# A change to a kernel

A Trainium2 kernel in raw Bass. Each change is traced through the code before it is run; then its result is given, and at the end why.

## The inputs

From the reference program:

~~~python
D_MODEL = 2048
BATCH = 1
SEQ = 256
DEPTH = 2
CHUNK = 64
GDN_HEADS = 8
GDN_HEAD_DIM = 128
GDN_WIDTH = GDN_HEADS * GDN_HEAD_DIM
GDN_CONV = 4
CONV_WIDTH = 1024
CONV_KERNEL = 31
ATT_HEADS = 8
ATT_KV_HEADS = 2
ATT_HEAD_DIM = 128
ATT_WIDTH = ATT_HEADS * ATT_HEAD_DIM
ATT_KV_WIDTH = ATT_KV_HEADS * ATT_HEAD_DIM
IDX_HEADS = 8
IDX_HEAD_DIM = 64
TOPK_MAX = 256
QBLOCK = 128
REL_BUCKETS = 32
REL_MAX_DIST = 128
N_BRANCH = 3
EPS = 1e-6
IN_SPLITS = (3 * GDN_WIDTH, GDN_WIDTH, GDN_HEADS, GDN_HEADS, 2 * CONV_WIDTH, CONV_WIDTH,
             ATT_WIDTH, ATT_KV_WIDTH, ATT_KV_WIDTH, ATT_WIDTH, IDX_HEADS * IDX_HEAD_DIM,
             IDX_HEAD_DIM, IDX_HEADS, N_BRANCH * D_MODEL)
N_IN = sum(IN_SPLITS)
kernel_name = 'hybrid_gdn_conformer_dsa_trunk'
_drawn_inputs = setup_inputs
def setup_inputs(seed: int = 0) -> dict:
    key = jax.random.key(seed)
    ks = jax.random.split(key, 24)
    d = D_MODEL
    def nrm(k, shape, scale):
        return jax.random.normal(k, shape, jnp.float32) * scale
    return {
        'x': nrm(ks[0], (BATCH, SEQ, d), 1.0),
        'c': nrm(ks[1], (BATCH, d), 1.0),
        'rel_bias': nrm(ks[2], (REL_BUCKETS, ATT_HEADS), 0.5),
        'w_ada': nrm(ks[3], (DEPTH, d, 3 * d), 0.5 * d ** -0.5),
        'b_ada': nrm(ks[4], (DEPTH, 3 * d), 0.02),
        'norm_g': 1.0 + nrm(ks[5], (DEPTH, d), 0.02),
        'w_in': nrm(ks[6], (DEPTH, d, N_IN), d ** -0.5),
        'b_gate': nrm(ks[7], (DEPTH, N_BRANCH * d), 0.02),
        'conv_a_w': nrm(ks[8], (DEPTH, GDN_CONV, 3 * GDN_WIDTH), GDN_CONV ** -0.5),
        'a_log': jnp.log(jax.random.uniform(ks[9], (DEPTH, GDN_HEADS), jnp.float32, 1.0, 16.0)),
        'dt_bias': -4.0 + nrm(ks[10], (DEPTH, GDN_HEADS), 0.5),
        'gdn_norm_g': 1.0 + nrm(ks[11], (DEPTH, GDN_HEAD_DIM), 0.02),
        'w_proj_a': nrm(ks[12], (DEPTH, GDN_WIDTH, d), GDN_WIDTH ** -0.5),
        'conv_b_w': nrm(ks[13], (DEPTH, CONV_KERNEL, CONV_WIDTH), CONV_KERNEL ** -0.5),
        'conv_b_b': nrm(ks[14], (DEPTH, CONV_WIDTH), 0.02),
        'ln_b_g': 1.0 + nrm(ks[15], (DEPTH, CONV_WIDTH), 0.02),
        'ln_b_b': nrm(ks[16], (DEPTH, CONV_WIDTH), 0.02),
        'w_proj_b': nrm(ks[17], (DEPTH, CONV_WIDTH, d), CONV_WIDTH ** -0.5),
        'q_norm_g': 1.0 + nrm(ks[18], (DEPTH, ATT_HEAD_DIM), 0.02),
        'k_norm_g': 1.0 + nrm(ks[19], (DEPTH, ATT_HEAD_DIM), 0.02),
        'w_proj_c': nrm(ks[20], (DEPTH, ATT_WIDTH, d), ATT_WIDTH ** -0.5),
        'w_out': nrm(ks[21], (DEPTH, d, d), d ** -0.5),
    }
def setup_inputs(seed=0):
    import zlib
    import numpy as np
    out = dict(_drawn_inputs(seed))
    spreads = {}
    factors = {'rel_bias': 4.21,
     'b_ada': 3.475,
     'norm_g': 7.317,
     'b_gate': 8.0,
     'gdn_norm_g': 8.0,
     'conv_b_b': 8.0,
     'ln_b_g': 8.0,
     'ln_b_b': 8.0,
     'q_norm_g': 8.0,
     'k_norm_g': 8.0}
    for name, (base, spread) in spreads.items():
        noise = np.random.default_rng([zlib.crc32(name.encode()), seed]).standard_normal(out[name].shape)
        drawn = base * np.exp(spread * noise) if base else spread * noise
        out[name] = jnp.asarray(drawn.astype(out[name].dtype))
    for name, factor in factors.items():
        out[name] = (out[name] * factor).astype(out[name].dtype)
    return out
~~~

## The kernel

This version passes the check below. Parts that the changes do not touch are left out, as marked.

~~~python
from contextlib import ExitStack
import math
import numpy as np
import concourse.bass as bass
from concourse import mybir
F32 = mybir.dt.float32
F32R = mybir.dt.float32r
ALU = mybir.AluOpType
ACT = mybir.ActivationFunctionType
AX = mybir.AxisListType
P = 128
D = 2048
T = 256
DEPTH = 2
KT = D // P
HEADS = 8
CHUNK = 64
NCH = T // CHUNK
TT = T // P
TAPS_A = 4
TAPS_B = 31
CW = 1024
CT = CW // P
KVH = 2
IH, IDIM = 8, 64
# ... lines 26 to 38 left out
MISC = IDIM + 3 * HEADS
# ... lines 40 to 44 left out
G_IN = KT // HK
# ... lines 46 to 67 left out
    def put(name, v, at=0):
# ... lines 69 to 94 left out
def trunk(nc, xt, cvec, rel_bias, w_ada, w_in, w_pa, w_pb, w_pc, w_out, params, consts, hot, out):
    ctx = ExitStack()
    with ctx:
        base = 16512
        def sb(name, kb, shape, dt=F32, off=0):
            return nc.alloc_sbuf_tensor_at(name, [P] + list(shape), dt, offset=base + int(kb * 1024) + off)
# ... lines 101 to 139 left out
        yh = sb("yh", 114, [CT, T], F32R)
        yl = sb("yl", 122, [CT, T], F32R)
# ... lines 142 to 145 left out
        pad = TAPS_B - 1
        upad = sb("upad", 170, [CT, pad + T])
# ... lines 148 to 155 left out
        sqk = sb("sqk", 146, [10, T])
        probs = sb("probs", 154, [HEADS, T])
        rl = sb("rl", 162, [HEADS, T])
        pt = sb("pt", 162, [TT, HEADS, P])
        oc = sb("oc", 170, [CT, T])
        mraw = sb("mraw", 187, [KT, MISC])
        mh = sb("mh", 187, [KT, MISC], F32R, KT * MISC * 4)
        ml = sb("ml", 187, [KT, MISC], F32R, 2 * KT * MISC * 4)
        mrow = sb("mrow", 205, [T])
        glt = sb("glt", 162, [4, T])
        cacc = sb("cacc", 192, [4, T])
# ... lines 167 to 172 stand in the diff
        vb = sb("vb", 193, [2, TT, P])
        kbg = sb("kbg", 195, [2, TT, P])
        nn = sb("nn", 197, [4, P])
        tm = sb("tm", 199, [4, P])
        um = sb("um", 201, [4, P])
        xm = sb("xm", 203, [4, P])
# ... lines 179 to 196 left out
        ps = nc.alloc_psum_tensor("ps", [P, 8, 512], F32)
        pb = [ps[:, 4 + n, :] for n in range(4)]
# ... lines 199 to 201 left out
        def sem(name):
            if name not in sems:
                sems[name] = ctx.enter_context(nc.semaphore(name))
            return sems[name]
        def c_(name, at=0, n=None):
            o, s = CON[name]
            return con[:, o + at:o + at + (n or s)]
        ident, ones = c_("ident"), c_("ones")
        def p_(layer, name, at=0, n=None):
# ... lines 211 to 215 left out
        gemm_free = [sem("gemm_free0"), sem("gemm_free1")]
# ... lines 217 to 223 left out
        SHIFT, SCALE, GATING = 0, 1, 2
        TURN = G_IN + G_PR
        UNIT_A, UNIT_W = 4, 3
# ... lines 227 to 230 left out
        def turn_units(layer, br, last):
            if br == "b":
                part = (layer, GATING, UNIT_A) if not last else (layer + 1, SHIFT, 0)
            elif br == "a":
                part = (layer + 1, SHIFT, UNIT_A) if not last else (layer + 1, SCALE, 0)
# ... lines 236 to 247 left out
        def _(sp):
# ... lines 249 to 252 left out
            sp.dma_start(xs[:], xt.rearrange("p (k t) -> p k t", t=T)).then_inc(sem("x_landed"), 16)
            sp.dma_start(par[:], params).then_inc(sem("par_landed"), 16)
            for part in (SHIFT, SCALE):
                with sp.Fori(0, KT // 4) as j:
                    for s in range(4):
                        sp.wait_ge(sem("ada_used"), j * 4 + (part * KT + s + 1))
                        sp.sem_inc(sem("load_issued"), 1)
                        sp.dma_start(adaw[s][:], w_ada[0, bass.ds((j * 4 + s) * P, P), part * D:(part + 1) * D]
                                     ).then_inc(ada_landed[s], 16)
            def store(layer):
                dst = out if layer == DEPTH - 1 else x1
                for j in range(4):
                    sp.wait_ge(sem("x_done"), 4 * layer + j + 1)
                    sp.dma_start(dst.rearrange("p (k t) -> p k t", t=T)[:, 4 * j:4 * j + 4], xs[:, 4 * j:4 * j + 4]
                                 ).then_inc(sem(f"stored{j}"), 16)
                for j in range(4):
                    sp.wait_ge(sem(f"stored{j}"), 16 * (layer + 1))
            for layer in range(DEPTH):
                h0 = layer * HCL
                def stream(src, col, k0, hc, slot):
                    sp.wait_ge(sem("raw_free"), hc + 1)
                    sp.sem_inc(sem("load_issued"), 1)
                    sp.dma_start(raw[:, slot], src[layer, :, k0:k0 + HK, bass.ds(col, GW)]
                                 ).then_inc(raw_landed[slot], 16)
                def group(src, col, hc, n=G_IN, unit=None):
                    for j in range(n):
                        stream(src, col, j * HK, hc + j, j % RING)
                        if unit and j % 4 == 1:
                            unit(j // 4)
                def mod_load(l, part, kt, u, s):
                    sp.wait_ge(sem("mod_used"), u + 1)
                    sp.sem_inc(sem("load_issued"), 1)
                    sp.dma_start(modw[s][:], w_ada[l, bass.ds(kt * P, P), part * D:(part + 1) * D]
                                 ).then_inc(mod_landed[s], 16)
# ... lines 287 to 293 left out
                for name, n in (("qc", 2), ("kc", 1), ("qi", 1)):
                    for g in range(n):
                        group(wi, COL[name] + g * GW, hc)
                        hc += G_IN
                        if name == "qc" and g == 0:
                            if layer == 0:
                                sp.wait_ge(sem("ada_used"), 4 + 2 * KT)
# ... lines 301 to 306 left out
                    if name == "qc":
                        if layer > 0:
                            sp.wait_ge(sem("w_used"), h0 - 4 * G_IN + RING)
                        else:
                            for n in range(2):
                                sp.wait_ge(sem(f"skew{n}"), 16 * HEADS // 2)
                        for qb in range(2):
# ... lines 314 to 317 left out
                            sp.dma_start(dst.rearrange("p (h k) -> p h k", h=HEADS), src
                                         ).then_inc(sem("bias_landed"), 16)
                for name, n in (("qkv", 6), ("zc", 2)):
                    with sp.Fori(0, n) as i:
                        group(wi, i * GW + COL[name], i * G_IN + hc)
                    hc += n * G_IN
                passes = mod_units(layer)
                for br in "cba":
                    if br == "b":
                        with sp.Fori(0, 2) as i:
# ... lines 328 to 336 stand in the diff
                    def turn(i, last):
                        plan = turn_units(layer, br, last) if br != "c" else None
                        unit = unit2 = None
                        if plan:
# ... lines 341 to 356 stand in the diff
                sp.dma_start(xs[:], src.rearrange("p (k t) -> p k t", t=T)).then_inc(sem("x_landed"), 16)
                for i in range(4):
                    unit = None
                    if layer < DEPTH - 1:
                        def unit(n):
                            for m in ((0, 1), (2,))[n]:
                                kt = UNIT_A + UNIT_W * i + m
                                mod_load(layer + 1, SCALE, kt, passes[2] + kt, kt % 2)
                    group(wo, i * GW, i * G_IN + hc, unit=unit)
# ... lines 366 to 370 left out
        def _(pool):
            for n in range(RING):
                pool.sem_inc(sem("raw_free"), 1)
# ... lines 374 to 376 left out
            with pool.Fori(0, DEPTH * HCL // RING) as i:
                for s in range(RING):
# ... lines 379 to 382 left out
                    pool.sem_inc(sem("raw_free"), 1)
        @block.scalar
        def _(act):
            A = nc.scalar
            def tanh_half(o, i, b=0.0):
                return A.activation(o, i, ACT.Tanh, bias=b, scale=0.5)
            def pairv(pair):
                return ps[:, 2 * pair:2 * pair + 2, :].rearrange("p b (c t) -> p (b c) t", t=T)
            def rounds(hc, n, s0=0):
                for j in range(n):
                    s = (s0 + j) % RING
                    uses = hc + (j - s)
                    act.wait_ge(raw_landed[s], uses * (16 // RING) + 16)
                    act.wait_ge(sem("w_used"), hc + (j + 1))
                    A.copy(wh[:, s], raw[:, s]).then_inc(sem("w_rounded"), 1)
# ... lines 398 to 402 left out
            tanh_half(cond[:], craw[:]).then_inc(sem("cond_tanh"), 1)
# ... lines 404 to 411 left out
            for h in range(HEADS):
# ... lines 413 to 419 left out
                A.copy(stage[:, h % 2, :], pb[2 + h % 2]).then_inc(sem("bias_row"), 1)
            act.sem_inc(sem("prep_wT"), 1)
            for layer in range(DEPTH):
                L1 = layer + 1
                hc = layer * HCL
                if layer > 0:
                    root_mean(layer)
                    rounds(hc, RING)
                for q in range(4):
                    act.wait_ge(sem("h_ready"), 4 * layer + q + 1)
                    A.copy(ah[:, 4 * q:4 * q + 4], merged[:, 4 * q:4 * q + 4]).then_inc(sem("hh_ready"), 1)
                    if layer == 0 and q < 2:
# ... lines 432 to 444 stand in the diff
                    act.wait_ge(sem("w_used"), hc)
                    if n == 1:
                        act.wait_ge(sem("misc_landed"), 32 * L1)
                        A.copy(mh[:], mraw[:]).then_inc(sem("mh_ready"), 1)
                    if n == 0:
                        act.wait_ge(sem("hT_ready"), 4 * L1)
                    if n < 2:
                        A.activation(sqk[:, 4 * n:4 * n + 4], pairv(n), ACT.Square)
                        A.activation(dst, pairv(n), ACT.Copy, scale=p_(layer, "q_g")).then_inc(gemm_free[n], 1)
                    elif n == 2:
                        kpart = ps[:, 0, :].rearrange("p (c t) -> p c t", t=T)
                        A.activation(sqk[:, 8:10], kpart, ACT.Square).then_inc(sem("sqk_ready"), 1)
                        A.copy(qk[:, 8:10], kpart)
                        A.copy(vt[:], ps[:, 1, :].rearrange("p (c t) -> p c t", t=T)).then_inc(gemm_free[0], 1)
                    else:
                        A.copy(dst, pairv(1)).then_inc(gemm_free[1], 1)
                act.wait_ge(sem("misc_done"), L1)
                A.copy(mrow[0:MISC, :], pb[0][0:MISC, 0:T]).then_inc(sem("mrow_ready"), 1)
                A.copy(ki[0:64, :], pb[0][0:64, 0:T]).then_inc(sem("ki_ready"), 1)
                act.wait_ge(sem("ki_ready"), L1)
                act.dma_start(ki[64:128, :], ki[0:64, :]).then_inc(sem("ki_copied"), 16)
                act.wait_ge(sem("qk_ss"), L1)
                A.activation(sqk[:, 8:10], pb[3].rearrange("p (c t) -> p c t", t=T), ACT.Sqrt,
                             bias=epsb[:, 0:1], scale=1.0 / P)
                A.activation(rq[:], pb[2][:, 0:HEADS * TT], ACT.Sqrt, bias=epsb[:, 2:3]).then_inc(sem("qk_rms"), 1)
                act.wait_ge(sem("tok_ready"), L1)
                tanh_half(gt2[:], tok[:, :, HEADS:2 * HEADS]).then_inc(sem("beta_tanh"), 1)
# ... lines 472 to 501 left out
                def attend_out(qb):
                    act.wait_ge(sem("pv_done"), 2 * layer + qb + 1)
                    A.copy(oc[:, :, qb * P:(qb + 1) * P], ps[:, 4:6, :].rearrange("p b (c t) -> p (b c) t", t=P)
                           ).then_inc(sem("oc_ready"), 1)
# ... lines 506 to 508 left out
                        act.wait_ge(sem("normed"), 4 * layer + n - 1)
# ... lines 510 to 515 left out
                    A.activation(nsq[n % 2][:], nsq[n % 2][:], ACT.Exp, scale=-0.5).then_inc(sem("nrs_ready"), 1)
                steps = [attend_relu, attend_exp, attend_pt, attend_out]
                for n in range(8):
# ... lines 519 to 522 left out
                    else:
# ... lines 524 to 531 left out
                        rounds(hc + 3, 2, 3)
                        norm_sq(3)
                        norm_rs(2)
                        rounds(hc + 5, 2, 1)
                        norm_rs(3)
                        rounds(hc + 7, 1, 3)
                    hc += 2 * RING
                    if 1 <= n <= 6:
                        act.wait_ge(sem("conv_a"), 6 * layer + n)
                        tanh_half(ctan[:], cacc[:]).then_inc(sem("conv_a_tanh"), 1)
# ... lines 542 to 548 stand in the diff
                    act.wait_ge(sem("w_used"), i * TURN + (at + G_IN))
                    act.wait_ge(sem("gate_free"), i + (n + 1))
                    for ct in range(4):
                        last = A.activation(gate[:, ct], ps[:, ct // 2, (ct % 2) * T:(ct % 2 + 1) * T], ACT.Tanh,
                                            bias=hbg[:, bass.ds(i * 4 + (GATE[br] * KT + ct), 1)], scale=0.5)
                    last.then_inc(sem("gate_ready"), 1)
                    act.wait_ge(sem("gate_ready"), i + (n + 1))
                    act.sem_inc(gemm_free[0], 1)
                with act.Fori(0, 4) as i:
                    n1 = i + (4 * layer + 1)
                    at = i * TURN + hc
# ... lines 560 to 566 left out
                    for lv in range(5):
# ... lines 568 to 573 left out
                        A.copy(xm[:], pb[0].rearrange("p (c t) -> p c t", t=P)).then_inc(sem("inv_xs"), 1)
# ... lines 575 to 586 left out
                def z_tanh(n, used):
                    act.wait_ge(sem("w_used"), used)
                    act.wait_ge(sem("zt_free"), 6 * layer + n + 1)
                    tanh_half(zt[:], pairv(n % 2)).then_inc(sem("zt_ready"), 1)
# ... lines 591 to 614 left out
                tanh_half(lnt[:], ub[:]).then_inc(sem("yb_tanh"), 1)
# ... lines 616 to 619 left out
                act.wait_ge(sem("w_used"), proj_end)
                A.copy(yh[:], ub[:]).then_inc(sem("yh_ready"), 1)
# ... lines 622 to 630 left out
                act.wait_ge(sem("w_used"), hc)
                A.copy(yh[:], qg).then_inc(sem("yh_ready"), 1)
# ... lines 633 to 658 left out
        def _(pe):
            M = nc.tensor
# ... lines 661 to 665 left out
            def gemm(hc, gn, pair, act_, n=G_IN, kv=False, before=None, quarter=None):
                pe.wait_ge(gemm_free[pair], gn + 1)
                for j in range(n):
# ... lines 669 to 672 left out
                    for k in range(HK):
# ... lines 674 to 677 left out
                        for ct in range(4):
# ... lines 679 to 681 left out
                            if kv and ct >= 2:
                                tt = ct - 2
                                mm = three(o, (mv[0][:, tt * P:(tt + 1) * P], mv[1][:, tt * P:(tt + 1) * P]),
                                           (wh[:, s, k, T:2 * T], wl[:, s, k, T:2 * T]), last, start)
                            else:
                                c = slice(ct * P, (ct + 1) * P)
                                mm = three(o, (wh[:, s, k, c], wl[:, s, k, c]), mv, last, start)
                    mm.then_inc(sem("w_used"), 1)
            for n in range(RING):
                pe.sem_inc(sem("w_used"), 1)
            for n in range(2):
                pe.sem_inc(gemm_free[n], 1)
            pe.wait_ge(sem("con_landed"), 16)
            def sum_squares(layer, q):
                pe.wait_ge(sem("sq_ready"), 4 * layer + q + 1)
                for kt in range(4 * q, 4 * q + 4):
                    mm = M.matmul(pb[1][:, 0:T], ones, merged[:, kt], start=kt == 0, stop=kt == KT - 1)
                if q == 3:
                    mm.then_inc(sem("ss_ready"), 1)
# ... lines 701 to 709 left out
            def mod_sum(part, half):
                for j in range(KT):
                    mm = M.matmul(pb[0][:, part * KT + j:part * KT + j + 1], acc[:, half, j * P:(j + 1) * P],
                                  ones[:, 0:1], start=True, stop=True)
                mm.then_inc(sem("mod_summed"), 1)
            H = (ah, al)
            Y = (yh, yl)
            for layer in range(DEPTH):
# ... lines 718 to 720 left out
                def group(pair, act_, n=G_IN, **kw):
                    nonlocal hc
                    gemm(hc, gn[pair], pair, act_, n, **kw)
                    hc += n
                    gn[pair] += 1
                if layer == 0:
                    for part in (SHIFT, SCALE):
                        pe.wait_ge(sem("ada_used"), 4 + (part + 1) * KT)
# ... lines 729 to 731 left out
                group(0, H)
                group(1, H)
                group(0, H)
                group(1, H)
                group(0, H, kv=True)
                group(1, H)
                pe.wait_ge(sem("misc_split"), L1)
                pe.wait_ge(sem("mods_ready"), L1)
                pe.wait_ge(sem("ub_ready"), L1)
                for kt in range(KT):
# ... lines 742 to 764 stand in the diff
                        pe.wait_ge(sem("oc_ready"), 2 * layer + 1)
                    for h in range(IH):
                        r = slice(64 * (h % 2), 64 * (h % 2) + 64)
                        o = pb[2 * (h % 2) + h // 4][:, (h // 2 % 2) * T:(h // 2 % 2) * T + keys]
                        mm = M.matmul(o, qi[r, h // 2, qb * P:(qb + 1) * P], ki[r, 0:keys], start=True, stop=True)
                    mm.then_inc(sem("idx_done"), 1)
                def logits(qb):
# ... lines 772 to 779 left out
                    for h in range(HEADS):
                        o = pb[h // 2][:, (h % 2) * T:(h % 2) * T + keys]
                        mm = M.matmul(o, qk[:, h, qb * P:(qb + 1) * P], qk[:, 8 + h // 4, 0:keys], start=True,
                                      stop=True)
                    mm.then_inc(sem("logits_done"), 1)
                def turn_probs(qb):
                    pe.wait_ge(sem("probs_ready"), 2 * layer + qb + 1)
                    if qb == 0:
                        pe.wait_ge(sem("gc_ready"), L1)
                    for kt in range(qb + 1):
                        for h in range(HEADS):
                            mm = M.transpose(ps[:, 4 + 2 * kt + h // 4, (h % 4) * P:(h % 4 + 1) * P],
                                             probs[:, h, kt * P:(kt + 1) * P], ident)
                    mm.then_inc(sem("pt_done"), 1)
                def values(qb):
                    pe.wait_ge(sem("pt_ready"), 2 * layer + qb + 1)
                    for kv in range(KVH):
                        for kt in range(qb + 1):
                            mm = M.matmul(ps[:, 4 + kv, :], vt[:, kt, kv * P:(kv + 1) * P],
                                          pt[:, kt, 4 * kv:4 * kv + 4, :].rearrange("p h t -> p (h t)"),
                                          start=kt == 0, stop=kt == qb)
                    mm.then_inc(sem("pv_done"), 1)
                steps = [index_scores, logits, turn_probs, values]
                def norm_sums(n):
                    pe.wait_ge(sem("nsq_ready"), 4 * layer + n + 1)
                    if n:
                        pe.wait_ge(sem("nrs_ready"), 4 * layer + n)
                    for b in range(2):
# ... lines 808 to 817 stand in the diff
                        for a in range(2):
                            for tt in range(TT):
                                m = 2 * a + tt
                                mm = f(o[:, m * P:(m + 1) * P], a, slice(tt * P, (tt + 1) * P), m)
                        return mm
                    def prep_k():
                        pe.wait_ge(sem("prep_in"), n1)
                        block4(pb[0], lambda o, a, t, m: M.matmul(o, gb[:, m], c_("tri"), start=True, stop=True)
                               ).then_inc(sem("prep_rows"), 1)
                        block4(pb[3], lambda o, a, t, m: M.transpose(o, vs[:, a, t], ident))
# ... lines 828 to 846 left out
                    def inv_y(lv):
                        pe.wait_ge(sem("inv_xs"), n1 * 5 + (lv - 4))
                        pe.wait_ge(sem("inv_t"), n1 * 5 + (lv - 4))
                        for a in range(4):
                            mm = M.matmul(pb[3][:, a * 64:a * 64 + 64], tm[:, a], halves(xm[:, a], lv + 1, 1),
                                          start=True, stop=True)
                        mm.then_inc(sem("inv_yu"), 1)
                        if lv < 4:
                            for a in range(4):
                                mm = M.matmul(pb[1][:, a * 64:a * 64 + 64], xm[:, a], halves(tm[:, a], lv + 1, 0),
                                              start=True, stop=True)
                            mm.then_inc(sem("inv_yt"), 1)
# ... lines 859 to 869 left out
                    pe.wait_ge(sem("y_split"), 3 * layer + 1)
                    gemm(i * TURN + (hc + G_IN), i + gn[1], 1, Y, G_PR,
                         before={kt - KT: steps for kt, steps in plan.items() if kt >= KT})
# ... lines 873 to 875 left out
                def ln_sum():
                    pe.wait_ge(sem("inv_u"), 6 * 4 * L1)
                    for kt in range(CT):
                        mm = M.matmul(pb[3][:, 0:T], ones, ub[:, kt], start=kt == 0, stop=kt == CT - 1)
                    mm.then_inc(sem("ln_sum"), 1)
                def ln_var():
                    pe.wait_ge(sem("ln_sq"), L1)
                    for kt in range(CT):
                        mm = M.matmul(pb[3][:, T:2 * T], ones, lnt[:, kt], start=kt == 0, stop=kt == CT - 1)
                    mm.then_inc(sem("ln_var"), 1)
                def scan_w(c):
                    tt = c // 2
                    pe.wait_ge(sem("scan_s"), 3 * layer + c)
                    for h in range(HEADS):
                        mm = M.matmul(ps[:, 4 + h // 4, (h % 4) * P:(h % 4 + 1) * P], wT[:, h, tt],
                                      state[:, h], start=True, stop=True)
                    mm.then_inc(sem("scan_w"), 1)
                def scan_o(c):
                    tt, r = c // 2, slice(CHUNK * (c % 2), CHUNK * (c % 2) + CHUNK)
# ... lines 895 to 899 left out
                    for h in range(HEADS):
# ... lines 901 to 903 left out
                        mm = M.matmul(o, vnew[c % 2][:, h], aT[:, h, tt, r], start=c == 0, stop=True)
                    mm.then_inc(sem("scan_o"), 1)
                    if c < NCH - 1:
                        for h in range(HEADS):
                            mm = M.matmul(ps[:, 4 + h // 4, (h % 4) * P:(h % 4 + 1) * P],
                                          kdec[:, h, tt * P:(tt + 1) * P], vnew[c % 2][:, h], start=True, stop=True)
                        mm.then_inc(sem("scan_k"), 1)
                def o_sums():
                    pe.wait_ge(sem("o_sq"), L1)
                    for b in range(4):
                        mm = M.matmul(pb[b], ones, osq[:, 2 * b:2 * b + 2].rearrange("p c t -> p (c t)"),
# ... lines 915 to 922 left out
                passes = mod_units(layer)
                with pe.Fori(0, 4) as i:
                    gemm(i * TURN + hc, i + gn[0], 0, H)
                    pe.wait_ge(sem("y_split"), 3 * layer + 2)
# ... lines 927 to 934 left out
                    pe.wait_ge(sem("y_split"), 3 * layer + 3)
# ... lines 936 to 944 left out
                steps = None
                if layer < DEPTH - 1:
# ... lines 947 to 951 left out
                    steps = {4: [scale_side, lambda: sum_squares(L1, 0)], 7: [lambda: sum_squares(L1, 1)],
# ... lines 953 to 958 left out
        def _(dve):
            V = nc.vector
            def done(s):
                V.drain().then_inc(sem(s), 1)
            def pairv(pair):
                return ps[:, 2 * pair:2 * pair + 2, :].rearrange("p b (c t) -> p (b c) t", t=T)
# ... lines 965 to 970 left out
            for n in range(2):
                dve.sem_inc(sem("mod_used"), 1)
            for name in ("glt_free", "gate_free", "zt_free"):
                dve.sem_inc(sem(name), 1)
# ... lines 975 to 985 left out
            for part in (SHIFT, SCALE):
                V.memset(acc[:, part], 0.0)
                with dve.Fori(0, KT // 4) as j:
                    for s in range(4):
                        V.drain()
                        dve.wait_ge(ada_landed[s], j * 16 + 16 * (part * 4 + 1))
                        V.scalar_tensor_tensor(acc[:, part], adaw[s][:], cond[:, bass.ds(j * 4 + s, 1)],
                                               acc[:, part], ALU.mult, ALU.add).then_inc(sem("ada_used"), 1)
# ... lines 994 to 998 left out
            def mod_unit(kt, u, s, which, last=KT - 1):
                V.drain()
                dve.wait_ge(mod_landed[s], (u - s) * 8 + 16)
                side = acc[:, which].rearrange("p (b n) -> p b n", b=4)
                wide = ps[:, 4:8, :]
                V.scalar_tensor_tensor(wide if UNIT_A <= kt < last else side,
                                       modw[s][:].rearrange("p (b n) -> p b n", b=4), cond[:, kt:kt + 1],
                                       wide if UNIT_A < kt <= last else side, ALU.mult, ALU.add
                                       ).then_inc(sem("mod_used"), 1)
# ... lines 1008 to 1011 left out
            for layer in range(DEPTH):
                L1 = layer + 1
                hc = layer * HCL + RING
                passes = mod_units(layer)
# ... lines 1016 to 1028 left out
                def h_low(q):
                    dve.wait_ge(sem("hh_ready"), 4 * layer + q + 1)
                    V.tensor_tensor(al[:, 4 * q:4 * q + 4], merged[:, 4 * q:4 * q + 4],
                                    ah[:, 4 * q:4 * q + 4].bitcast(F32), ALU.subtract).then_inc(sem("hT_ready"), 1)
                for q in range(4):
# ... lines 1034 to 1038 left out
                    for kt in range(4 * q, 4 * q + 4):
                        m = V.tensor_scalar(merged[:, kt], merged[:, kt], gsc[:, kt:kt + 1] if layer == 0 else 1.0,
                                            mods[:, kt:kt + 1], ALU.mult, ALU.add)
                    m.then_inc(sem("h_ready"), 1)
                    if q:
                        h_low(q - 1)
                h_low(3)
# ... lines 1046 to 1053 stand in the diff
                        for ct in range(4 * half, 4 * half + 4):
                            o = ps[:, 4 + ct // 2, (ct % 2) * T:(ct % 2 + 1) * T]
                            back = pad - n
                            w = p_(layer, "conv_b", ct * TAPS_B + back, 1)
                            if n == 0:
                                V.tensor_scalar(o, upad[:, ct, back:back + T], w, None, ALU.mult)
                            else:
                                V.scalar_tensor_tensor(o, upad[:, ct, back:back + T], w, o, ALU.mult, ALU.add)
                        V.drain()
                def conv_b_out(half):
# ... lines 1064 to 1073 left out
                V.tensor_tensor(ml[:], mraw[:], mh[:].bitcast(F32), ALU.subtract).then_inc(sem("misc_split"), 1)
# ... lines 1075 to 1078 left out
                dve.wait_ge(sem("misc_turned"), L1)
                V.tensor_copy(tok[:], pb[1][:, 0:TT * MISC].rearrange("p (a n) -> p a n", a=TT)[:, :, MH:]
                              ).then_inc(sem("tok_ready"), 1)
# ... lines 1082 to 1146 left out
                def cumulated():
                    V.tensor_copy(gc[:], pb[0][:, P:P + 32].rearrange("p (n a h) -> p n a h", n=2, a=TT))
                    V.drain()
                    V.tensor_tensor(kde[:], gc[:, 1], gc[:, 0], ALU.subtract).then_inc(sem("gc_ready"), 1)
                def conv_a(i):
                    dve.wait_ge(sem("w_used"), hc + (i + 1) * G_IN)
                    wide = pairv(i % 2)
                    for back in range(TAPS_A):
                        for ct in range(4):
# ... lines 1156 to 1158 left out
                            else:
                                last = V.scalar_tensor_tensor(cacc[:, ct, back:], wide[:, ct, 0:T - back], w,
# ... lines 1161 to 1163 left out
                    last.then_inc(gemm_free[i % 2], 1)
# ... lines 1165 to 1182 left out
                conv_a(4)
                normalise(1)
                silu_a(4)
                conv_a(5)
                silu_a(5)
                done("silu_done")
# ... lines 1189 to 1209 stand in the diff
                    dst = merged[:, bass.ds(i * 4, 4), :] if first else merged[:, 4 * i:4 * i + 4]
                    if first:
                        V.scalar_tensor_tensor(dst, gate[:], 1.0, pairv(1), ALU.add, ALU.mult
                                               ).then_inc(gemm_free[1], 1)
                    else:
                        V.scalar_tensor_tensor(pairv(1), gate[:], 1.0, pairv(1), ALU.add, ALU.mult)
                        V.drain()
                        V.tensor_tensor(dst, dst, pairv(1), ALU.add).then_inc(gemm_free[1], 1)
                    done("gate_free")
                    dve.sem_inc(sem("merge_done"), 1)
                def prep_inputs(i):
                    V.tensor_copy(gb[:].rearrange("p (a c) t -> p a c t", a=2),
# ... lines 1222 to 1228 stand in the diff
                    def bank(n):
                        return pb[n].rearrange("p (a c t) -> p a c t", a=2, t=P)
                    dve.wait_ge(sem("prep_rows"), n1)
                    V.tensor_tensor(dd[:].rearrange("p (a c) t -> p a c t", a=2), bank(0), scal(gc[:, 0]),
                                    ALU.subtract)
                    V.drain()
                    V.tensor_tensor(nn[:], dd[:], spread(c_("above"), 1, [P, 4, P]), ALU.max)
                    V.tensor_tensor(um[:], dd[:], spread(c_("below"), 1, [P, 4, P]), ALU.min
# ... lines 1237 to 1256 left out
                    idb = spread(ident, 1, [P, 4, P])
                    V.tensor_tensor(tm[:], idb, ns[:], ALU.subtract).then_inc(sem("inv_t"), 1)
                    dve.wait_ge(sem("inv_t0"), n1)
                    V.tensor_tensor(um[:], idb, pb[3].rearrange("p (c t) -> p c t", t=P), ALU.subtract
                                    ).then_inc(sem("inv_u"), 1)
                    V.drain()
                    level(1)
                    q = qkv[:, bass.ds(i * 2, 2), :]
                    V.tensor_tensor(q, q, egr[:].rearrange("p (a c) t -> p a (c t)", a=2), ALU.mult)
# ... lines 1266 to 1271 stand in the diff
                            level(lv + 1)
                        dve.wait_ge(sem("inv_yu"), n1 * 5 + (lv - 5))
                        u = halves(um[:], lv, 1)
                        V.tensor_tensor(u, u, pb[3][:, 0:256].rearrange("p (m g s) -> p m g s", m=4, s=1 << lv),
                                        ALU.subtract).then_inc(sem("inv_u"), 1)
                        if lv < 5:
                            dve.wait_ge(sem("inv_yt"), n1 * 4 + (lv - 4))
                            t = halves(tm[:], lv, 0)
                            V.tensor_tensor(t, t, pb[1][:, 0:256].rearrange("p (m g s) -> p m g s", m=4, s=1 << lv),
                                            ALU.subtract).then_inc(sem("inv_t"), 1)
# ... lines 1282 to 1295 stand in the diff
                    u = uu[r, :, tt * P:(tt + 1) * P]
                    if c == 0:
                        V.tensor_copy(vnew[0][r], u).then_inc(sem("scan_v"), 1)
                    else:
                        dve.wait_ge(sem("scan_w"), 3 * layer + c)
                        V.tensor_tensor(vnew[c % 2][r], u, ps[r, 4:6, :].rearrange("p b (c t) -> p (b c) t", t=P),
                                        ALU.subtract).then_inc(sem("scan_v"), 1)
                def scan_s(c):
                    dve.wait_ge(sem("scan_k"), 3 * layer + c + 1)
                    for h in range(HEADS):
# ... lines 1306 to 1308 left out
                        else:
                            last = V.scalar_tensor_tensor(state[:, h], state[:, h], elast[:, h, c:c + 1], dk,
# ... lines 1311 to 1334 left out
                for ct in range(CT):
# ... lines 1336 to 1338 left out
                for ct in range(CT):
                    V.tensor_scalar(ub[:, ct], ub[:, ct], p_(layer, "ln_b", ct, 1), None, ALU.add)
                done("ln_out")
                z_silu(3, 1, zs[1])
                def o_recip(half):
                    V.reciprocal(ors[:, 4 * half:4 * half + 4], ors[:, 4 * half:4 * half + 4])
# ... lines 1345 to 1358 stand in the diff
                V.scalar_tensor_tensor(qg, qg, p_(layer, "gdn_g"), ors[:], ALU.mult, ALU.mult)
                done("o_normed")
                dve.wait_ge(sem("yh_ready"), 3 * layer + 2)
                V.tensor_tensor(yl[:], ub[:], yh[:].bitcast(F32), ALU.subtract).then_inc(sem("y_split"), 1)
# ... lines 1363 to 1368 stand in the diff
                        l, part, kt = plan
                        at = passes[(part + 1) % 3] + kt
                        k0 = 0 if last else i * 4
                        if last:
                            V.memset(acc[:, 1 - part], 0.0)
                        for n in range(4):
                            mod_unit(k0 + (kt + n), k0 + (at + n), n % 2, 0 if part == GATING else 1 - part)
# ... lines 1376 to 1381 left out
                dve.wait_ge(sem("yh_ready"), 3 * layer + 3)
                V.tensor_tensor(yl[:], qg, yh[:].bitcast(F32), ALU.subtract).then_inc(sem("y_split"), 1)
# ... lines 1384 to 1406 left out
                for j in range(4):
# ... lines 1408 to 1411 left out
                    dve.wait_ge(sem("w_used"), hc)
                    for ct in range(4):
                        n = 4 * j + ct
                        o = ps[:, 2 * (j % 2) + ct // 2, (ct % 2) * T:(ct % 2 + 1) * T]
                        last = V.scalar_tensor_tensor(xs[:, n], o, gout[:, n:n + 1], xs[:, n], ALU.mult, ALU.add)
                    last.then_inc(gemm_free[j % 2], 1)
# ... lines 1418 to 1453 left out
~~~

## The check

Each version is built for the chip and then run in the instruction-level simulator with its race detector on. The run must end, and the outputs must be finite and agree with the reference within bounds. A version can fail by a data race, a semaphore race, a deadlock, NaN or inf, wrong values, a read of memory that it has not written, or a refusal by the build. The simulator fills memory that was never written with NaN and refuses most reads of bytes that still belong to an earlier tile.

## Change 1, to the kernel above

~~~diff
--- before.py
+++ after.py
@@ -167,6 +167,8 @@
         ctan = sb("ctan", 196, [4, T])
         zs = [sb("zs0", 187, [CT, T]), sb("zs1", 195, [CT, T])]
         zt = sb("zt", 203, [4, T])
+        zsc = sb("zsc", 98, [CT, T])
+        ztc = sb("ztc", 114, [4, T])
         nsq = [sb("nsq0", 195, [4, T]), sb("nsq1", 199, [4, T])]
         kn = sb("kn", 187, [2, T])
         vs = sb("vs", 191, [2, T])
@@ -328,9 +330,9 @@
                             group(wi, i * GW + COL["zb"], i * G_IN + hc)
                         group(wi, COL["za"], hc + 2 * G_IN)
                         def unit(n):
-                            if n == 1:
+                            if n == 0:
                                 sp.wait_ge(sem("o_sq"), layer + 1)
-                                for m in range(UNIT_A):
+                                for m in range(2):
                                     mod_load(layer, GATING, m, passes[0] + m, m % 2)
                         group(wi, COL["za"] + GW, hc + 3 * G_IN, unit=unit)
                         hc += 4 * G_IN
@@ -341,16 +343,21 @@
                             l, part, kt = plan
                             at = passes[(part + 1) % 3] + kt
                             k0 = 0 if last else i * 4
+                            def load(n):
+                                mod_load(l, part, k0 + (kt + n), k0 + (at + n), n % 2)
                             def unit(n):
-                                mod_load(l, part, k0 + (kt + n), k0 + (at + n), n % 2)
+                                if br == "b" and i == 0:
+                                    for m in ((-2, -1), (0, 1))[n]:
+                                        load(m)
+                                else:
+                                    load(n)
                             def unit2(n):
-                                unit(2)
-                                unit(3)
+                                load(2)
+                                load(3)
                         group(wi, i * GW + (COL["gate"] + GATE[br] * D), i * TURN + hc, unit=unit)
                         group(wp[br], i * GW, i * TURN + (hc + G_IN), G_PR, unit=unit2)
-                    with sp.Fori(0, 3) as i:
-                        turn(i, False)
-                    turn(3, True)
+                    for i in range(4):
+                        turn(i, i == 3)
                     hc += 4 * TURN
                 sp.wait_ge(sem("y_split"), 3 * (layer + 1))
                 src = xt if layer == 0 else x1
@@ -432,13 +439,14 @@
                         rounds(hc + 2 * q, 2, 2 * q)
                 hc += RING
                 for i in range(2):
-                    rounds(hc, 2 * G_IN)
+                    rounds(hc, G_IN)
+                    act.wait_ge(sem("w_used"), hc + G_IN)
+                    act.wait_ge(sem("glt_free"), 2 * layer + i + 1)
+                    A.copy(glt[:], pairv(0)).then_inc(gemm_free[0], 1)
+                    rounds(hc + G_IN, G_IN)
                     hc += 2 * G_IN
                     act.wait_ge(sem("w_used"), hc)
-                    act.wait_ge(sem("glt_free"), i + (2 * layer + 1))
-                    tanh_half(glt[:], pairv(1)).then_inc(sem("glt_ready"), 1)
-                    act.wait_ge(sem("glt_ready"), i + (2 * layer + 1))
-                    act.sem_inc(gemm_free[1], 1)
+                    tanh_half(pairv(1), pairv(1)).then_inc(sem("glt_ready"), 1)
                 for n, dst in enumerate((qk[:, 0:4], qk[:, 4:8], None, qi[:])):
                     rounds(hc, G_IN)
                     hc += G_IN
@@ -542,7 +550,7 @@
                     if n >= 6:
                         act.wait_ge(sem("w_used"), hc)
                         act.wait_ge(sem("zt_free"), 6 * layer + n - 5)
-                        tanh_half(zt[:], pairv(n % 2)).then_inc(sem("zt_ready"), 1)
+                        tanh_half(ztc[:], pairv(n % 2)).then_inc(sem("zt_ready"), 1)
                 act.wait_ge(sem("yc_ready"), L1)
                 A.copy(yh[:], oc[:]).then_inc(sem("yh_ready"), 1)
                 def gate_tanh(i, br, at, n):
@@ -742,23 +750,26 @@
                     mm = three(pb[0][0:MISC, 0:T], (mh[:, kt], ml[:, kt]), (ah[:, kt], al[:, kt]),
                                kt == KT - 1, kt == 0)
                 mm.then_inc(sem("misc_done"), 1)
-                pe.wait_ge(sem("mrow_ready"), L1)
-                for tt in range(TT):
-                    mm = M.transpose(pb[1][:, tt * MISC:(tt + 1) * MISC], mrow[0:MISC, tt * P:(tt + 1) * P],
-                                     c_("ident", 0, MISC)[0:MISC, :])
-                mm.then_inc(sem("misc_turned"), 1)
-                pe.wait_ge(sem("sqk_ready"), L1)
-                pe.wait_ge(sem("ki_ready"), L1)
-                for h in range(HEADS):
+                def turn_misc():
+                    pe.wait_ge(sem("mrow_ready"), L1)
                     for tt in range(TT):
-                        M.matmul(pb[2][:, h * TT + tt:h * TT + tt + 1], sqk[:, h, tt * P:(tt + 1) * P],
-                                 ones[:, 0:1], start=True, stop=True)
-                M.matmul(pb[3], ones, sqk[:, 8:10].rearrange("p c t -> p (c t)"), start=True, stop=True
-                         ).then_inc(sem("qk_ss"), 1)
-                pe.wait_ge(sem("tok_ready"), L1)
+                        mm = M.transpose(pb[1][:, tt * MISC:(tt + 1) * MISC], mrow[0:MISC, tt * P:(tt + 1) * P],
+                                         c_("ident", 0, MISC)[0:MISC, :])
+                    mm.then_inc(sem("misc_turned"), 1)
+                def qk_sums():
+                    pe.wait_ge(sem("sqk_ready"), L1)
+                    for h in range(HEADS):
+                        for tt in range(TT):
+                            M.matmul(pb[2][:, h * TT + tt:h * TT + tt + 1], sqk[:, h, tt * P:(tt + 1) * P],
+                                     ones[:, 0:1], start=True, stop=True)
+                    M.matmul(pb[3], ones, sqk[:, 8:10].rearrange("p c t -> p (c t)"), start=True, stop=True
+                             ).then_inc(sem("qk_ss"), 1)
+                qk_sums()
                 def index_scores(qb):
                     keys = P * (qb + 1)
                     if qb == 0:
+                        pe.wait_ge(sem("ki_ready"), L1)
+                        pe.wait_ge(sem("tok_ready"), L1)
                         pe.wait_ge(sem("ki_copied"), 16 * L1)
                         pe.wait_ge(sem("qk_rms"), L1)
                     else:
@@ -808,10 +819,13 @@
                         mm = M.matmul(pb[2 + b], ones, nsq[n % 2][:, 2 * b:2 * b + 2].rearrange("p c t -> p (c t)"),
                                       start=True, stop=True)
                     mm.then_inc(sem("norm_ss"), 1)
+                inside = {0: {1: [turn_misc], 4: [lambda: index_scores(0)]}, 2: {4: [lambda: turn_probs(0)]},
+                          6: {6: [lambda: turn_probs(1)]},
+                          7: {4 * m + 2: [lambda m=m: norm_sums(m)] for m in range(4)}}
                 for n in range(8):
-                    steps[n % 4](n // 4)
-                    group(n % 2, H, before={4 * m + 2: [lambda m=m: norm_sums(m)] for m in range(4)} if n == 7
-                          else None)
+                    if n not in (0, 2, 6):
+                        steps[n % 4](n // 4)
+                    group(n % 2, H, before=inside.get(n))
                 with pe.Fori(0, 4) as i:
                     n1 = i + (4 * layer + 1)
                     def block4(o, f):
@@ -1046,8 +1060,8 @@
                 V.memset(upad[:, :, 0:pad], 0.0)
                 def glu(i):
                     dve.wait_ge(sem("glt_ready"), 2 * layer + i + 1)
-                    V.scalar_tensor_tensor(upad[:, 4 * i:4 * i + 4, pad:], glt[:], 1.0, pairv(0), ALU.add, ALU.mult
-                                           ).then_inc(gemm_free[0], 1)
+                    V.scalar_tensor_tensor(upad[:, 4 * i:4 * i + 4, pad:], pairv(1), 1.0, glt[:], ALU.add, ALU.mult
+                                           ).then_inc(gemm_free[1], 1)
                     done("glt_free")
                 def conv_b(half, n0, n1):
                     for n in range(n0, n1):
@@ -1189,21 +1203,16 @@
                 hc += 6 * G_IN
                 def z_silu(n, half, zbuf):
                     dve.wait_ge(sem("zt_ready"), 6 * layer + n + 1)
-                    V.scalar_tensor_tensor(zbuf[:, 4 * half:4 * half + 4], zt[:], 1.0, pairv(half), ALU.add,
+                    tanh = ztc if n < 2 else zt
+                    V.scalar_tensor_tensor(zbuf[:, 4 * half:4 * half + 4], tanh[:], 1.0, pairv(half), ALU.add,
                                            ALU.mult).then_inc(gemm_free[half], 1)
                     done("zt_free")
-                z_silu(0, 0, zs[0])
+                z_silu(0, 0, zsc)
                 for n in range(4):
                     dve.wait_ge(sem("nrs_ready"), 4 * layer + n + 1)
                     V.scalar_tensor_tensor(qkv[:, 4 * n:4 * n + 4], qkv[:, 4 * n:4 * n + 4],
                                            P ** -0.5 if n < 2 else 1.0, nsq[n % 2][:], ALU.mult, ALU.mult
                                            ).then_inc(sem("normed"), 1)
-                dve.wait_ge(sem("oc_ready"), 2 * L1)
-                V.scalar_tensor_tensor(oc[:, 0:4], oc[:, 0:4], 0.5, zs[0][:, 0:4], ALU.mult, ALU.mult)
-                z_silu(1, 1, zs[0])
-                hc += 2 * G_IN
-                V.scalar_tensor_tensor(oc[:, 4:8], oc[:, 4:8], 0.5, zs[0][:, 4:8], ALU.mult, ALU.mult)
-                done("yc_ready")
                 def merge(i, at, n, first):
                     dve.wait_ge(sem("gate_ready"), i + (n + 1))
                     dve.wait_ge(sem("w_used"), i * TURN + (at + TURN))
@@ -1222,7 +1231,7 @@
                                   spread(gdec[:, :, bass.ds(i * 2, 2)].rearrange("p c a -> p a c"), 3, [P, 2, TT, P]))
                     V.tensor_copy(kn[:], qkv[:, bass.ds(i * 2 + 8, 2), :])
                     V.tensor_copy(vs[:], qkv[:, bass.ds(i * 2 + 16, 2), :]).then_inc(sem("prep_in"), 1)
-                def prep_turn(i):
+                def prep_turn(i, between=None):
                     n1 = i + (4 * layer + 1)
                     def scal(t):
                         return spread(t[:, :, bass.ds(i * 2, 2)].rearrange("p c a -> p a c"), 3, [P, 2, TT, P])
@@ -1266,6 +1275,8 @@
                     V.tensor_copy(elast[:, bass.ds(i * 2, 2), :],
                                   egr[:].rearrange("p (a c) (x t) -> p a (c x) t", a=2, t=CHUNK)[:, :, :, CHUNK - 1]
                                   ).then_inc(sem("egr_used"), 1)
+                    if between:
+                        between()
                     for lv in range(1, 6):
                         dve.wait_ge(sem("inv_x"), n1 * 5 + (lv - 5))
                         if lv < 5:
@@ -1282,14 +1293,22 @@
                     merge(i, hc, 12 * layer, True)
                     dve.wait_ge(sem("prep_uw"), n1)
                     V.tensor_copy(uu[:, bass.ds(i * 2, 2), :].rearrange("p a (c t) -> p a c t", c=TT), bank(1))
+                def split_yc():
+                    dve.wait_ge(sem("yh_ready"), 3 * layer + 1)
+                    V.tensor_tensor(yl[:], oc[:], yh[:].bitcast(F32), ALU.subtract).then_inc(sem("y_split"), 1)
+                    V.drain()
+                V.drain()
                 prep_inputs(0)
-                dve.wait_ge(sem("yh_ready"), 3 * layer + 1)
-                V.tensor_tensor(yl[:], oc[:], yh[:].bitcast(F32), ALU.subtract).then_inc(sem("y_split"), 1)
-                V.drain()
-                with dve.Fori(0, 3) as i:
-                    prep_turn(i)
-                    prep_inputs(i + 1)
-                prep_turn(3)
+                dve.wait_ge(sem("oc_ready"), 2 * L1)
+                V.scalar_tensor_tensor(oc[:, 0:4], oc[:, 0:4], 0.5, zsc[:, 0:4], ALU.mult, ALU.mult)
+                z_silu(1, 1, zsc)
+                hc += 2 * G_IN
+                V.scalar_tensor_tensor(oc[:, 4:8], oc[:, 4:8], 0.5, zsc[:, 4:8], ALU.mult, ALU.mult)
+                done("yc_ready")
+                for i in range(4):
+                    prep_turn(i, split_yc if i == 0 else None)
+                    if i < 3:
+                        prep_inputs(i + 1)
                 hc += 4 * TURN
                 def scan_v(c):
                     tt, r = c // 2, slice(CHUNK * (c % 2), CHUNK * (c % 2) + CHUNK)
@@ -1345,14 +1364,12 @@
                 dve.wait_ge(sem("o_rms"), L1)
                 o_recip(0)
                 V.memset(acc[:, 0], 0.0)
-                for n in (0, 1):
-                    mod_unit(n, passes[0] + n, n % 2, 0)
                 z_silu(4, 0, zs[0])
                 dve.wait_ge(sem("yb_tanh"), L1)
                 V.scalar_tensor_tensor(ub[:], lnt[:], 1.0, ub[:], ALU.add, ALU.mult)
                 V.drain()
                 V.scalar_tensor_tensor(ub[:], ub[:], 0.25, zs[1][:], ALU.mult, ALU.mult).then_inc(sem("yb_ready"), 1)
-                for n in (2, 3):
+                for n in (0, 1):
                     mod_unit(n, passes[0] + n, n % 2, 0)
                 o_recip(1)
                 V.drain()
@@ -1363,6 +1380,8 @@
                 z_silu(5, 1, zs[0])
                 hc += 4 * G_IN
                 V.scalar_tensor_tensor(qg, qg, 0.5, zs[0][:], ALU.mult, ALU.mult).then_inc(sem("ya_ready"), 1)
+                for n in (2, 3):
+                    mod_unit(n, passes[0] + n, n % 2, 0)
                 def turn_mods(i, br, last):
                     plan = turn_units(layer, br, last)
                     if plan:
~~~

### Trace

1. Hunks in order.
 - `zsc` (98 KB, [8,256] fp32, 8 KiB) and `ztc` (114 KB, 4 KiB) are new.
 - SP: the `o_sq` wait moves to `n == 0` and covers units 0, 1 only. Units 2, 3 load in turn b, i = 0, and the turn loop is unrolled.
 - ACT: `glt` now holds `pairv(0)`; the tanh goes in place into `pairv(1)`. z tanh for n = 6, 7 goes to `ztc`.
 - PE: `turn_misc`, `index_scores(0)` and `turn_probs` move inside groups. The waits on `ki_ready` and `tok_ready` move.
 - DVE: `glu` operands swap, `z_silu` uses `zsc`/`ztc`, `prep_inputs(0)` comes before the c output, `split_yc` runs inside `prep_turn(0)`, and `mod_unit` 0..3 move later.

2. Ring constants. `unit` fires at `j % 4 == 1` with n up to 1, so G_IN = 8 and HK = 2. `hc += 2 * RING` beside one group gives RING = 4. `w_used` starts at 4.

3. GLU on ACT, layer 0, i = 0. hc = 4, and `rounds(4, 8)` handles chunks 4..11. The wait `w_used >= 12` is 4 + 8, meaning the first group is complete. The copy waits `glt_free >= 1`, which is preset. For i = 1 it needs 2, given by `done("glt_free")` in glu(0), which needs only `glt_ready` 1. PE's second `group(0)` waits `gemm_free[0] >= 2`, raised by the copy. Its second `group(1)` waits `gemm_free[1] >= 2`, raised by glu(0). There is no cycle, and each group keeps one increment.

4. Does `glt_ready`, raised by the tanh, cover the earlier copy of `glt`? The Trainium skill's TensorE page makes ScalarE a strict FIFO, and the tanh is later on that queue. The value is (tanh + 1) * u as before. The DVE instruction has one PSUM tensor and one SBUF tensor, within the one-PSUM-input rule of the skill's PSUM page. The ScalarE in-place write is fp32, so its dtype is legal.

5. Are increments of `gemm_free` by two engines confusable? glu(1) raises [1] to 3, PE then runs the next group on pair 1, and ACT's n = 1 copy raises it only after that group's `w_used`. They are chained.

6. `qk_sums` without `ki_ready`: it writes pb[2], pb[3] while ACT reads pb[0]. `sqk_ready` covers all ten rows, and conv_b's use of those banks ended at `ub_ready`. `turn_misc` writes pb[1] after `mrow_ready`. `index_scores(0)` overwrites all four: pb[0] is covered by `ki_ready`, pb[1] by `tok_ready`, pb[2] and pb[3] by `qk_rms`. The waits removed outside are present inside.

7. Can the inner steps starve? kt = 1 is in chunk 0, kt = 4 in chunk 2, kt = 6 in chunk 3, taking the `before` keys as kt. ACT has rounded four chunks ahead, so PE reaches each step without ACT's next `rounds`. Group 2 needs conv_a(0) before `turn_probs(0)`, and ACT at n = 1 already waits `conv_a` 6*layer+1, ahead of `attend_pt(0)`. Group 6 needs conv_a(4), which ACT waits for at n = 5. Steps 0, 2, 6 are skipped outside and run once inside. The gemm accumulates in banks 0..3, the steps in 4..7, so a start flag cannot clear a gemm's bits.

8. `prep_inputs(0)` now precedes `dve.wait_ge(sem("oc_ready"), 2 * L1)`. prep_k writes pb[0] after `prep_in`; attend_out(1) reads `ps[:, 4:6]`. What orders these? DVE first waits `nrs_ready` 4*layer+4, raised by `norm_rs(3)`. After norm_rs(3) the printed ACT lines show no attention step, so attend_out(1) lies before it on ACT's queue. That also covers the norm sums in pb[2], pb[3]. The order holds through ACT and then DVE.

9. SBUF under the moved prep. `kn` 187..189 and `vs` 191..193 overlap zs0, which `zsc` now replaces for n < 2. `cacc` (192..196) is finished at `silu_done`. The added `V.drain()` puts the normalised `qkv` before its reads. `xm` at 203 overlaps `zt`, but the z tanh is in `ztc`.

10. `ztc` lies under `yh`. ACT writes `yh` only after `yc_ready`, a drain after z_silu(1). In layer 1, `yh`'s last PE readers belong to the previous layer's a branch, before its projection. The second write of `ztc` waits `zt_free` 6*layer+2, given by z_silu(0). z_silu(2) to z_silu(5) read `zt`, matching `z_tanh`. The owner of 98..106 is in the left-out allocations, so that overlap is not decided here.

11. `split_yc` runs before level 1's `inv_x` wait. PE waits `y_split` 3*layer+1 between the H gemm and the Y gemm. DVE before that point waits `prep_rows`, `inv_t0` and unseen ones. Their producers must be in plan keys below KT; the plan is left out. It also reads `oc` (170..178) after `dd` and `egr` are written, whose addresses are left out. The `yh_ready` wait is met by the copy before ACT's loop.

12. Mod units. For b, i = 0, kt = 4: loads -2, -1 give k = 2, 3 in slots 0, 1, then 4, 5, then 6, 7. Middle trip i = 1: 8, 9, 10, 11. Last turn: k0 = 0, one load per call. Unit u waits `mod_used >= u + 1` with 2 preset, so unit u-2 is consumed. DVE runs 0, 1, then 2, 3, in the same order and slots. `acc[:, 0]` is cleared before unit 0.

13. Does this block SP? SP waits at chunk 1 of the last za group for `o_sq`, then at chunk 1 of turn b's gate group for units 0, 1. Unit 0 on DVE now follows `yb_tanh`. ACT rounds four chunks ahead, so rounding chunk 2 of the za group before `o_sq`, or chunk 2 of the gate group before `yb_tanh`, would close a cycle. The ACT lines there are left out, so no cycle is shown. Units 2, 3 on DVE follow z_silu(5) and `ya_ready`; their loads need only units 0, 1, which is no cycle by itself.

14. The unrolled loops pass integers to `bass.ds`. `hc` is advanced after `prep_inputs(0)`, which does not use it, and before `merge` reads it.

15. Weighing. Every printed chain closes. The riskiest new access is prep_k's write of pb[0] against attend_out(1), closed by the `nrs_ready` wait ahead of `prep_inputs(0)`. What remains is unseen: the owner of 98 KB, the buffers over `oc`, and ACT's rounding around `o_sq` and `yb_tanh`, where a deadlock would be the likeliest failure. The forecast is a pass.

Verdict before the run: it passes the check (chance of passing: 70 in 100).

### Result

The version passed the check. It also gave the right result on a Trainium2 chip.

## Why change 1 passed

A near version failed with a data race:

~~~text
RaceCondition: Single-core race (core 0)
READ(qkv_83) without proper synchronization with prior op WRITE(qkv_83) which is DVE instruction #528, but this READ is only synchronized with DVE instructions through #527.
Prior Instruction I-18650 : DVE TensorScalarPtr wait:S[nrs_ready]>=3 out=[dt.float32@qkv_83_set+2048:[[6144, 128], [1, 1024]]] in=[dt.float32@qkv_83_set+2048:[[6144, 128], [1, 1024]], 1, dt.float32@nsq0_112_set:[[1024, 128], [1, 1024]]] op0=AluOpType.mult reverse0=False op1=AluOpType.mult reverse1=False apply_transpose=False is_tensor_scalar_addr=False is_scalar_tensor_tensor=True is_tensor_tensor_scan=False negate_second_output=False  update:S[normed]++1
[cut]
~~~

From that version to this one:

~~~diff
--- before.py
+++ after.py
@@ -1298,4 +1298,5 @@
                     V.tensor_tensor(yl[:], oc[:], yh[:].bitcast(F32), ALU.subtract).then_inc(sem("y_split"), 1)
                     V.drain()
+                V.drain()
                 prep_inputs(0)
                 dve.wait_ge(sem("oc_ready"), 2 * L1)
~~~

The weak place is `prep_inputs(0)`, moved ahead of the c-branch output. It copies `qkv[:, bass.ds(i * 2 + 8, 2), :]` into `kn` on the Vector engine just after the loop that normalises `qkv` there. Formerly `done("yc_ready")`, a drain, stood between. The change moves that below and puts a bare `V.drain()` in front of `prep_inputs(0)`.

The near version lacks only that drain. Its prior write starts at element 2048 = 8 × 256, spans 1024, and waits `nrs_ready` >= 3. That is n = 2 in layer 0, writing `qkv[:, 8:12]`. The message does not name the reader; likely it is the `kn` copy of rows 8 and 9.

"Only synchronized ... through #527" fits the semaphores. ACT's `act.wait_ge(sem("normed"), 4 * layer + n - 1)` needs 2 at n = 3, covering writes n = 0 and 1, so the last `nrs_ready` wait leaves n = 2 uncovered. #527 is likely n = 1.

The deciding rule is on the Trainium skill's VectorE page: a same-engine read after write is not safe on program order alone. The message enforces it. The near version's chip behaviour was not run; this version also gave the right result on a chip.

The trace in hindsight. Step 9 decided it: "The added `V.drain()` puts the normalised `qkv` before its reads." Step 15 ranked `prep_k`'s write of pb[0] as the riskiest access instead, but the near run shows the `qkv` read was the exposed one.

Step 12 is false in "Last turn: k0 = 0, one load per call": `unit2` calls `load(2)` and `load(3)`, two loads in one call; only `unit` makes one.

Steps 10, 11 and 13 rested on left-out lines: the owner of 98 KB, the buffers over `oc`, and ACT's rounding around `o_sq` and `yb_tanh`. Step 8 also needed attention lines not printed. The clean run settles these for this version. Step 4 took a strict FIFO queue as covering the earlier copy's completion; the check raised no race there.

To carry over. When a Vector read is moved up past a drain that stood after its producer on the same engine, check that a drain or a wait reaching that producer's completion still stands between them; a semaphore wait may cover only the earlier writes.
